# A change to a kernel

A Trainium2 kernel in raw Bass. Each change is traced through the code before it is run; then its result is given, and at the end why.

## The inputs

From the reference program:

~~~python
D_MODEL = 1024
BATCH = 1
SEQ = 512
DEPTH = 1
N_HEADS = 8
HEAD_DIM = 64
ATTN_WIDTH = N_HEADS * HEAD_DIM
MOBA_BLOCK = 256
MOBA_TOPK = 3
Q_CHUNK = 128
POOL_WINDOWS = (2, 4, 8, 16)
N_POOL_GROUPS = len(POOL_WINDOWS)
POOL_WIDTH = D_MODEL // 2
POOL_GROUP_IN = POOL_WIDTH // N_POOL_GROUPS
POOL_GROUP_OUT = D_MODEL // N_POOL_GROUPS
N_BRANCHES = 2
IN_PROJ_WIDTH = 3 * ATTN_WIDTH + POOL_WIDTH + N_BRANCHES * D_MODEL
N_EXPERT_GROUPS = 4
EXPERTS_PER_GROUP = 8
N_EXPERTS = N_EXPERT_GROUPS * EXPERTS_PER_GROUP
TOP_K_INNER = 2
EXPERT_HIDDEN = 256
N_ADA = 6
EPS = 1e-6
kernel_name = "hybrid_moba_pool_hiermoe_adaln"
_drawn_inputs = setup_inputs
def setup_inputs(seed: int = 0) -> dict:
    key = jax.random.key(seed)
    ks = jax.random.split(key, 24)
    f32 = jnp.float32
    L, D = DEPTH, D_MODEL
    def nrm(k, shape, s):
        return jax.random.normal(k, shape, f32) * s
    return {
        "x": nrm(ks[0], (BATCH, SEQ, D), 1.0),
        "c": nrm(ks[1], (BATCH, D), 1.0),
        "w_ada": nrm(ks[2], (L, D, N_ADA * D), 0.5 * D ** -0.5),
        "b_ada": nrm(ks[3], (L, N_ADA * D), 0.01),
        "norm1": 1.0 + nrm(ks[4], (L, D), 0.05),
        "w_in": nrm(ks[5], (L, D, IN_PROJ_WIDTH), D ** -0.5),
        "q_norm": 1.0 + nrm(ks[6], (L, HEAD_DIM), 0.05),
        "k_norm": 1.0 + nrm(ks[7], (L, HEAD_DIM), 0.05),
        "w_attn_up": nrm(ks[8], (L, ATTN_WIDTH, D), ATTN_WIDTH ** -0.5),
        "w_pool": nrm(ks[9], (L, N_POOL_GROUPS, POOL_GROUP_IN, POOL_GROUP_OUT), POOL_GROUP_IN ** -0.5),
        "pool_scale": 1.0 + nrm(ks[10], (L, D), 0.1),
        "w_out": nrm(ks[11], (L, D, D), D ** -0.5),
        "norm2": 1.0 + nrm(ks[12], (L, D), 0.05),
        "w_router_g": nrm(ks[13], (L, D, N_EXPERT_GROUPS), D ** -0.5),
        "b_router_g": nrm(ks[14], (L, N_EXPERT_GROUPS), 0.01),
        "w_router_e": nrm(ks[15], (L, D, N_EXPERTS), D ** -0.5),
        "b_router_e": nrm(ks[16], (L, N_EXPERTS), 0.01),
        "w1": nrm(ks[17], (L, N_EXPERT_GROUPS, EXPERTS_PER_GROUP, D, EXPERT_HIDDEN), D ** -0.5),
        "w3": nrm(ks[18], (L, N_EXPERT_GROUPS, EXPERTS_PER_GROUP, D, EXPERT_HIDDEN), D ** -0.5),
        "w2": nrm(ks[19], (L, N_EXPERT_GROUPS, EXPERTS_PER_GROUP, EXPERT_HIDDEN, D), EXPERT_HIDDEN ** -0.5),
    }
def setup_inputs(seed=0):
    import zlib
    import numpy as np
    out = dict(_drawn_inputs(seed))
    spreads = {}
    factors = {'b_ada': 4.5,
     'norm1': 5.324,
     'q_norm': 8.0,
     'k_norm': 8.0,
     'pool_scale': 3.319,
     'norm2': 3.939,
     'b_router_g': 8.0,
     'b_router_e': 8.0}
    for name, (base, spread) in spreads.items():
        noise = np.random.default_rng([zlib.crc32(name.encode()), seed]).standard_normal(out[name].shape)
        drawn = base * np.exp(spread * noise) if base else spread * noise
        out[name] = __import__('jax').numpy.asarray(drawn.astype(out[name].dtype))
    for name, factor in factors.items():
        out[name] = (out[name] * factor).astype(out[name].dtype)
    return out
~~~

## The kernel

This version passes the check below. Parts that the changes do not touch are left out, as marked.

~~~python
from contextlib import ExitStack
import concourse.bass as bass
from concourse import mybir
F32 = mybir.dt.float32
F32R = mybir.dt.float32r
BF16 = mybir.dt.bfloat16
I32 = mybir.dt.int32
ALU = mybir.AluOpType
ACT = mybir.ActivationFunctionType
AX = mybir.AxisListType
P = 128
T, D = 512, 1024
TT, KT = T // P, D // P
# ... lines 14 to 19 left out
E = NG * EPG
F = 256
FT = F // P
SLOTS = 64
PAIRS = E // 2
MAXB = 2 * T // SLOTS
# ... lines 26 to 28 left out
RING = 6
# ... lines 30 to 32 left out
def hybrid_trunk(nc, x, c, w_ada, b_ada, norm1, w_in, q_norm, k_norm, w_attn_up, w_pool, pool_scale, w_out,
# ... lines 34 to 49 left out
    with ctx:
        def sb(name, shape, dt=F32):
            return ctx.enter_context(nc.sbuf_tensor(name, shape, dt))
        def sem(name):
            return ctx.enter_context(nc.semaphore(name))
        bank = ctx.enter_context(nc.psum_tensor("bank", [P, 8, CH], F32))
        xs = sb("xs", [P, TT, D])
        hT_at = nc.sbuf_base
        hT = sb("hT", [P, KT, T])
        late_at = nc.sbuf_base
        late = sb("late", [P, 2 * 6144])
        g1b = sb("g1b", [P, D])
# ... lines 62 to 66 left out
        acc = sb("acc", [P, 2, D])
        probs = sb("probs", [P, 2, 2, CH])
        ident = sb("ident", [P, P])
# ... lines 70 to 74 left out
        fold = sb("fold", [P, SLOTS])
# ... lines 76 to 89 left out
        gidx = sb("gidx", [P, PAIRS], I32)
        sidx = sb("sidx", [P, PAIRS], I32)
        slotv = sb("slotv", [P, PAIRS, 4])
        iotas = sb("iotas", [P, 128])
        xtab = sb("xtab", [P, MAXB + 1], I32)
# ... lines 95 to 114 left out
        def carve(base, start, *shape):
            n = 1
            for s in shape:
                n *= s
            v = base[:, start:start + n]
            names = "abcd"[:len(shape)]
            if len(shape) == 1:
                return v
            return v.rearrange(f"p ({' '.join(names)}) -> p {' '.join(names)}", **dict(zip(names[1:], shape[1:])))
        AR = arena[:, :]
        OU = late[:, 0:8192]
        MG = late[:, 8192:12288]
        mergedT = MG.rearrange("p (k t) -> p k t", k=KT)
        slot = [carve(AR, 0, 4096), OU[:, 0:4096], OU[:, 4096:8192], carve(AR, 4096, 4096),
                carve(AR, 18432, 4096)]
        qT = carve(AR, 8192, HP, T)
        kT = carve(AR, 10240, HP, T)
        vt = carve(AR, 12288, TT, AW)
        pT = carve(AR, 14336, 4, T)
        attnT = carve(AR, 16384, HP, T)
        sg = carve(AR, 18432, KT, T)
        qn = carve(AR, 22528, 2, AW)
        PT = carve(AR, 22528, 2, 2, TT, P)
# ... lines 138 to 140 left out
        rows = [acc[:, v, 0:CH] for v in range(2)]
# ... lines 142 to 145 left out
        IDX_GROUPS = [range(0, 2), range(2, PAIRS)]
        idx_bank = lambda g: bank[:, (2, 7)[g], :]
        HT = hT[:, :, :].rearrange("p a b -> p (a b)")
        PR = probs[:, :, :, :].rearrange("p a b c -> p (a b c)")
        xg = carve(HT, 0, 2, D)
        xgT = [carve(HT, 3072, KT, P), carve(HT, 2048, KT, P)]
        place = []
        for qs, starts in zip(IDX_GROUPS, ([HT[:, 3072 + 128 * t:] for t in range(TT)],
                                           [PR[:, 1024:], HT[:, 2048:], late[:, 10240:], late[:, 11264:]])):
            e_ = 2 * len(qs)
            place.append([b[:, 0:e_ * SLOTS // 2].bitcast(BF16).rearrange("p (e s) -> p e s", e=e_) for b in starts])
        c32 = carve(PR, 1024, KT, 32)
        vecs = PR[0:32, 1280:1280 + P]
        halves = xv[:, 6:8]
# ... lines 160 to 165 stand in the diff
        iota_s = iotas[:, 0:SLOTS]
        iota_e = iotas[:, 64:64 + E]
        iota_g = iotas[:, 96:96 + NG]
        iota_b = iotas[:, 100:100 + MAXB]
        ring = [AR[:, 6144 * s:6144 * (s + 1)] for s in range(4)] + [late[:, 0:6144], late[:, 6144:12288]]
        w13 = [carve(r, 2048 if s == 1 else 0, 2, KT, F) for s, r in enumerate(ring)]
        w2s = [carve(r, 0 if s == 1 else 4096, FT, D) for s, r in enumerate(ring)]
        yg = carve(AR, 12288, TT, 2, D)
        yHL = nc.alloc_sbuf_tensor_at("y_parts", [P, LAST, 2, D], F32R, offset=arena_at + 4 * 20480)
        spreadT = nc.alloc_sbuf_tensor_at("slot_to_token", [P, LAST, TT, P], F32R, offset=hT_at + 4 * 1024)
        iota_t = HT[:, 0:T]
# ... lines 177 to 180 left out
        RT = acc[:, :, :].rearrange("p a b -> p (a b)")
        def worker(base, size):
            used = [0]
            def take(*shape):
# ... lines 185 to 189 left out
                return carve(base, used[0] - n, *shape)
# ... lines 191 to 197 left out
        tok1, tokg = (work(PAIRS) for _ in range(2))
        work = worker(route[:, :], ROUTE)
        oh1, oh2, rk = (work(TT, E) for _ in range(3))
        cnt = work(E)
# ... lines 202 to 208 stand in the diff
                  ("ada", 2, 1), ("ada", 3, 0), ("ada", 3, 1), ("in", 2), ("in", 3), ("ada", 4, 0), ("in", 6),
                  ("ada", 4, 1), ("in", 7), ("ada", 5, 0), ("in", 4), ("ada", 5, 1), ("in", 5), ("up",),
                  ("out", 0), ("out", 1)]
        SLOT = [0, 1, 2, 3, 0, 1, 2, 4, 2, 4, 0, 1, 0, 0, 1, 1, 0, 0, 1, 1, 0, 1, 2]
        at = {k: n for n, k in enumerate(CHUNKS)}
# ... lines 214 to 230 left out
        silu_ready = sem("silu_ready")
# ... lines 232 to 304 left out
        w13_loaded = [sem(f"w13_loaded{i}") for i in range(RING)]
        w2_loaded = [sem(f"w2_loaded{i}") for i in range(RING)]
        xg_loaded = [sem(f"xg_loaded{i}") for i in range(2)]
        xt_ready = sem("xt_ready")
# ... lines 309 to 316 stand in the diff
        y_drained = sem("y_drained")
        y_stored = [sem(f"y_stored{i}") for i in range(3)]
        yg_loaded = [sem(f"yg_loaded{i}") for i in range(TT)]
# ... lines 320 to 357 left out
        def overflow_count(eng):
            eng.wait_ge(xtab_ready, 1)
            return eng.value_load(xtab[0:1, MAXB:MAXB + 1], min_val=0, max_val=MAXB)
        def overflow_blocks(eng, n, body, before=None, after=None):
            with eng.If(n > 0):
                if before:
                    before()
                with eng.Fori(0, n) as b:
# ... lines 366 to 379 stand in the diff
                + [("cols", 0), ("g2", 0), ("g2", 1)] + [("A", m) for m in range(KT)])
        side_no = {k: n for n, k in enumerate(SIDE)}
# ... lines 382 to 393 left out
        def _(sp):
            sp.dma_start(cols[:, C_, :], c.rearrange("b (p k) -> (b p) k", k=KT)).then_inc(c_loaded, 16)
            for n, k in enumerate(CHUNKS):
# ... lines 397 to 399 left out
                if n >= 4:
# ... lines 401 to 404 left out
                    elif old[0] == "in":
# ... lines 406 to 408 left out
                        elif units <= U_P:
# ... lines 410 to 412 left out
                    elif old in ADA_NOW:
# ... lines 414 to 424 left out
                elif k[0] == "in":
                    src = win_v[:, :, CH * k[1]:CH * (k[1] + 1)]
                    dst = slot[SLOT[n]].rearrange("p (k n) -> p k n", k=KT)
                elif k[0] == "up":
# ... lines 429 to 435 left out
            def load13(e, s):
                sp.dma_start(w13[s][:, 0].rearrange("p k f -> p (k f)"), w1_v[e]).then_inc(w13_loaded[s], 16)
                sp.dma_start(w13[s][:, 1].rearrange("p k f -> p (k f)"), w3_v[e]).then_inc(w13_loaded[s], 16)
# ... lines 439 to 446 stand in the diff
                    load2(e + j, (e + j) % RING)
            load13(0, 0)
            load2(0, 0)
            load13(3, 3)
            load2(3, 3)
            sp.wait_ge(yo_done, TT)
            load13(1, 1)
            load13(4, 4)
            for t in range(TT):
                if t == TT - 1:
                    sp.wait_ge(yo_done, 2 * TT)
                    load2(1, 1)
                sp.wait_ge(xn2_ready, t + 1)
                sp.dma_start(xn2_d[P * t:P * (t + 1), :], xn2[:, t, :]).then_inc(xn2_stored, 16)
            load13(2, 2)
# ... lines 462 to 477 stand in the diff
                for src, dst in ((w1_v, w13[0][:, 0].rearrange("p k f -> p (k f)")),
                                 (w3_v, w13[0][:, 1].rearrange("p k f -> p (k f)")),
# ... lines 480 to 499 left out
            rows_of(y_d, yg_loaded)
            n_over = overflow_count(sp)
            sp.wait_ge(y_done, PAIRS)
            overflow_blocks(sp, n_over, overflow, overflow_zeros, overflow_rows)
            for n in range(2 * TT):
                t, w = n % TT, slice(CH * (n // TT), CH * (n // TT + 1))
# ... lines 506 to 509 left out
        def _(pe):
            mm = nc.tensor.matmul
            def chunk_here(k):
                pe.wait_ge(slot_loaded[slot_of(k)], 16 * turn_of(k))
            def x_transposes(ks, t):
                for k in ks:
                    last = nc.tensor.transpose(bank[:, k, P * t:P * (t + 1)],
                                               xn[:, t, P * k:P * (k + 1)], ident[:, :])
                last.then_inc(xT_ready, 1)
            def unit_half(u, h):
                ch = IN[u // 4]
                w = slot[slot_of(ch)].rearrange("p (k n) -> p k n", k=KT)
                if h == 0:
                    if u >= U_P:
                        pe.wait_ge(wL_ready, u - U_P + 1)
                    elif u == 0:
# ... lines 526 to 529 left out
                for k in range(4 * h, 4 * h + 4):
# ... lines 531 to 536 left out
                    if u < U_K:
                        last = mm(bank[:, u % 2, :], hT[:, k, m:m + P], w[:, k, :], start=k == 0, stop=k == 7)
                        if u == U_K - 1 and k < KT - 1:
                            last.then_inc(hT_used, 1)
                    elif u < U_P:
                        mm(bank[:, u % 2, :], hH[:, k, m:m + P], cH[:, k, :], start=k == 0, stop=False)
                        mm(bank[:, u % 2, :], hH[:, k, m:m + P], cL[:, k, :], start=False, stop=False)
                        last = mm(bank[:, u % 2, :], hL[:, k, m:m + P], cH[:, k, :], start=False, stop=k == 7)
# ... lines 545 to 664 left out
            mm(bank[:, 6, 16:48], vecs, ident[0:32, 0:32], start=True, stop=True).then_inc(vecs_ready, 1)
# ... lines 666 to 704 left out
            def project(t, h):
# ... lines 706 to 709 left out
                for k in range(KT):
# ... lines 711 to 716 left out
                    last = mm(bank[:, n % 2, :], mL[:, k, ts], w_out_high(h, k), start=False, stop=k == KT - 1)
                last.then_inc(yo_done, 1)
            def h2_transposes(t):
# ... lines 720 to 723 left out
                for k in range(KT):
                    last = nc.tensor.transpose(bank[:, 2 + 2 * (t % 2) + k % 2, P * (k // 2):P * (k // 2 + 1)],
                                               xn2[:, t, k:D:KT], ident[:, :])
                last.then_inc(h2T_psum, 1)
            def router(t):
# ... lines 729 to 731 left out
                for k in range(KT):
                    mm(o, h2T[:, t % 2, k, :], wr[:, k, :], start=k == 0, stop=False)
                mm(o, ones[0:1, :], br[:, :], start=False, stop=True).then_inc(logits_ready, 1)
# ... lines 735 to 749 left out
            for t in range(TT):
                for s in range(t):
                    mm(bank[:, 7, 32 * t:32 * (t + 1)], onesb[:, :], maskm[:, s, :], start=s == 0, stop=False)
                mm(bank[:, 7, 32 * t:32 * (t + 1)], lowb[:, :], maskm[:, t, :], start=t == 0, stop=True)
            for s in range(TT):
                last = mm(bank[:, 7, 128:160], onesb[:, :], maskm[:, s, :], start=s == 0, stop=s == TT - 1)
            last.then_inc(rank_ready, 1)
            def slot_sums(g, pairs=None):
                pe.wait_ge(place_ready, g + 1)
                for q in pairs or IDX_GROUPS[g]:
                    for c, rhs in ((0, tokc[:, :, :]), (2, oh2b[:, :, 2 * q:2 * q + 2])):
                        for t in range(TT):
                            e = 2 * (q - IDX_GROUPS[g][0])
                            lhs = place[g][t][:, e:e + 2, :].rearrange("p e s -> p (e s)")
                            last = mm(idx_bank(g)[:, 4 * q + c:4 * q + c + 2], lhs, rhs[:, t, :],
                                      start=t == 0, stop=t == TT - 1)
                    if q >= STORED:
                        i = q - STORED
                        for t in range(TT):
                            e = 2 * (q - IDX_GROUPS[g][0])
                            lhs = place[g][t][:, e:e + 2, :].rearrange("p e s -> p (e s)")
                            last = mm(idx_bank(g)[:, 64 + 6 * i:64 + 6 * i + 6], lhs,
                                      cparts[:, t, 2 * i:2 * i + 2, :].rearrange("p e c -> p (e c)"),
                                      start=t == 0, stop=t == TT - 1)
                if q == IDX_GROUPS[g][-1]:
                    last.then_inc(idx_psum, 1)
            keep_warm(2, 5)
            slot_sums(0)
            keep_warm(7, 5)
            def gather_transposes(q):
                pe.wait_ge(xg_loaded[q % 2], 16 * (q // 2 + 1))
                if q >= 1:
                    pe.wait_ge(xgT_ready, q)
                    pe.wait_ge(xgT_act, q)
                for k in range(KT):
# ... lines 785 to 837 stand in the diff
                    last = mm(bank[:, n, :], spreadT[:, i, t, :], yHL[:, i, part, w],
                              start=i == 0 and part == 0, stop=i == LAST - 1 and part == 1)
                if i == LAST - 1:
                    last.then_inc(spread_done, 1)
            counts = []
# ... lines 843 to 855 stand in the diff
            for n in range(6, 8):
                spread(STORED, n)
            for n in range(2 * TT):
                if n % TT == 0:
                    pe.wait_ge(yL_ready, 2 + n // TT)
                spread(PAIRS - 1, n)
            def overflow(b):
                pe.wait_ge(x_place, b + 1)
                for n in range(2 * TT):
                    mm(bank[0:SLOTS, 0, 0:2], xplace[:, n, :], tokc[:, n % TT, :],
                       start=n == 0, stop=n == 2 * TT - 1)
                for n in range(TT, 2 * TT):
                    last = mm(bank[0:SLOTS, 0, 2:3], xplace[:, n, :], onesb[:, 0:1],
# ... lines 869 to 871 left out
                for k in range(KT):
                    last = nc.tensor.transpose(bank[:, k // 4, P * (k % 4):P * (k % 4 + 1)],
                                               xg[:, 0, k:D:KT], ident[:, :])
# ... lines 875 to 877 left out
                for k in range(KT):
                    r = slice(SLOTS * (k % 2), SLOTS * (k % 2 + 1))
                    last = mm(bank[r, 2, :].rearrange("p (w f) -> p w f", w=2), xgT[0][:, k, 0:SLOTS],
                              w13[0][:, :, k, :], start=k < 2, stop=k >= KT - 2)
                last.then_inc(x_ab, 1)
                pe.wait_ge(x_ab_drained, b + 1)
                for w in range(2):
                    for ft in range(FT):
                        last = mm(bank[:, 4, SLOTS * (2 * w + ft):SLOTS * (2 * w + ft + 1)],
                                  absb[:, 0, F * w + ft:F * (w + 1):FT], fold[:, :], start=True, stop=True)
                last.then_inc(x_st, 1)
                pe.wait_ge(x_hid, b + 1)
                for ft in range(FT):
                    for h in range(2):
                        last = mm(bank[0:SLOTS, 6 + h, :], hid[:, 0, ft, :],
                                  w2s[0][:, ft, CH * h:CH * (h + 1)], start=ft == 0, stop=ft == FT - 1)
                last.then_inc(x_y, 1)
            overflow_blocks(pe, counts[0], overflow)
        @block.scalar
        def _(act):
            sc = nc.scalar
# ... lines 899 to 902 left out
            for h in range(2):
                r = slice(HD * h, HD * (h + 1))
# ... lines 905 to 907 left out
            sc.activation(cth, cols[:, C_, :], ACT.Tanh, scale=0.5).then_inc(cact_ready, 1)
            for t in range(TT):
                act.wait_ge(x_loaded[t], 16)
                sc.activation(xn[:, t, :], xs[:, t, :], ACT.Square, accum_out=st[:, t:t + 1]).then_inc(x_sq, 1)
            for k in range(1, KT, 2):
                act.wait_ge(ab1_ready, 2)
                act.wait_ge(xT_ready, 4 if k < 6 else 8)
                sc.activation(hT[:, k, :], bank[:, k, :], ACT.Identity, bias=ab1[:, 1, k:k + 1],
                              scale=ab1[:, 0, k:k + 1]).then_inc(hT_act, 1)
# ... lines 917 to 936 left out
            def weights_high(u):
# ... lines 938 to 943 left out
                sc.copy(wH[:, u % 2], unit_weights(u)).then_inc(wH_ready, 1)
            for u in range(UNITS):
# ... lines 946 to 948 left out
                if u in (1, U_V - 1):
# ... lines 950 to 954 left out
                    for k in range(KT):
# ... lines 956 to 959 left out
                        sc.copy(cH[:, k, :], w[:, k, :]).then_inc(cH_ready, 1)
                if u == 2:
                    act.wait_ge(hT_dve, 4)
                    act.wait_ge(ada_rows_done, 4)
                    for k in range(KT):
                        sc.copy(hH[:, k, :], hT[:, k, :]).then_inc(hH_ready, 1)
# ... lines 966 to 970 left out
                if u == 0:
                    act.dma_start(g1b[:, :], b_ada[0, 2 * D:3 * D].partition_broadcast(P)).then_inc(g_bias_loaded, 16)
                    act.dma_start(g2b[:, :], b_ada[0, 5 * D:6 * D].partition_broadcast(P)).then_inc(g_bias_loaded, 16)
                if u < U_V:
                    if u >= 1:
                        act.wait_ge(qk_var, u)
                    sc.activation(sqbuf, bank[:, u % 2, :], ACT.Square).then_inc(qk_sq, 1)
                elif u < U_P:
                    sc.copy(vt[:, u - U_V, :], bank[:, u % 2, :]).then_inc(unit_drained_act, 1)
                elif u < U_GP:
                    sc.copy(pT[:, u - U_P, :], bank[:, u % 2, :]).then_inc(unit_drained_act, 1)
                else:
# ... lines 983 to 988 left out
                    sc.activation(sg[:, to, :], bank[:, u % 2, :], ACT.Tanh, scale=0.5).then_inc(unit_drained_act, 1)
                if 0 <= a - 2 < STEPS:
                    attend_out(a - 2)
            def out_weights_high(h, ks):
# ... lines 993 to 995 left out
                for k in ks:
                    sc.copy(w_out_high(h, k), w[:, k, :]).then_inc(oH_ready, 1)
            def merged_high(m):
                act.wait_ge(side_drained, side_no[("A", m)] + 1)
                sc.copy(mH[:, m, :], mergedT[:, m, :]).then_inc(mH_ready, 1)
# ... lines 1001 to 1010 left out
            def square(t):
# ... lines 1012 to 1014 left out
                sc.activation(xn2[:, t, :], xs[:, t, :], ACT.Square,
                              accum_out=st[:, 8 + t:9 + t]).then_inc(x1_sq, 1)
            def modulate(t):
# ... lines 1018 to 1023 left out
                for k in range(1, KT, 2):
                    last = sc.activation(h2T[:, t % 2, k, :],
                                         bank[:, 3 + 2 * (t % 2), P * (k // 2):P * (k // 2 + 1)], ACT.Identity,
                                         bias=ab2[:, 1, k:k + 1], scale=ab2[:, 0, k:k + 1])
# ... lines 1028 to 1034 left out
            sc.activation(gexp, gdif, ACT.Exp).then_inc(exp_out, 1)
            act.wait_ge(exp_in, 2)
            sc.activation(edif, edif, ACT.Exp).then_inc(exp_out, 1)
# ... lines 1038 to 1061 stand in the diff
                sc.copy(yHL[:, i, 0, w], ysb[(STORED + i) % 3][:, w]).then_inc(yH_ready, 1)
            counts = []
            def near_end():
                counts.append(overflow_count(act))
                for h in range(2):
# ... lines 1067 to 1073 stand in the diff
                act.wait_ge(x_ab, b + 1)
                sc.copy(absb[:, 0, :], bank[:, 2, :]).then_inc(x_ab_drained, 1)
                act.wait_ge(x_st, b + 1)
                sc.activation(th[:, 0].rearrange("p f s -> p (f s)"), bank[:, 4, 0:FT * SLOTS],
                              ACT.Tanh, scale=0.5).then_inc(x_th, 1)
            overflow_blocks(act, counts[0], overflow)
        @block.vector
        def _(dve):
# ... lines 1082 to 1087 left out
            def ada(i, steps=range(4)):
# ... lines 1089 to 1098 left out
                for kk in steps:
                    cc = cols[:, C_, 4 * half + kk:4 * half + kk + 1]
                    if half == 0 and kk == 0:
                        ins = v.tensor_scalar(acc[:, b, :], w[:, kk, :], cc, None, ALU.mult)
                    else:
                        ins = v.scalar_tensor_tensor(out=acc[:, b, :], in0=w[:, kk, :], scalar=cc,
                                                     in1=acc[:, b, :], op0=ALU.mult, op1=ALU.add)
# ... lines 1106 to 1110 left out
            v.memset(PR[:, 1024:1280], 0.0)
# ... lines 1112 to 1358 left out
            def one_hot(g, ts):
                qs = IDX_GROUPS[g]
                es, n = slice(2 * qs[0], 2 * qs[-1] + 2), 2 * len(qs)
# ... lines 1362 to 1366 left out
            def indices(g):
                a, b = IDX_GROUPS[g][0], IDX_GROUPS[g][-1] + 1
# ... lines 1369 to 1375 left out
                for x in range(2):
                    r = slice(SLOTS * x, SLOTS * (x + 1))
# ... lines 1378 to 1380 left out
            def weights_of_last():
                es, S = slice(2 * STORED, E), [P, TT, 2 * LAST]
# ... lines 1383 to 1389 left out
            def weights_by_slot():
                for i in range(LAST):
                    for x in range(2):
                        r = slice(SLOTS * x, SLOTS * (x + 1))
                        a = 64 + 6 * i + 3 * x
                        v.tensor_reduce(cws[r, i:i + 1], bank[r, 7, a:a + 3], AX.X, ALU.add)
                v.tensor_copy(toks, tokg[:, STORED:PAIRS])
            one_hot(0, range(TT))
            indices(0)
            one_hot(1, range(0, 2))
# ... lines 1400 to 1424 stand in the diff
                    dve.wait_ge(y_stored[q % 3], 16 * (q // 3))
                for h in range(2):
                    w = slice(CH * h, CH * (h + 1))
                    last = v.tensor_tensor(ysb[q % 3][:, w], bank[:, 6 + h, :], g2b[:, w], ALU.mult)
                last.then_inc(y_drained, 1)
            def drain_last(i):
                q = STORED + i
                dve.wait_ge(y_done, q + 1)
                dve.wait_ge(y_stored[q % 3], 16 * (q // 3))
                for h in range(2):
                    w = slice(CH * h, CH * (h + 1))
# ... lines 1436 to 1441 left out
            def y_low(i, h):
                w = slice(CH * h, CH * (h + 1))
                dve.wait_ge(yH_ready, 2 * i + h + 1)
                last = v.tensor_tensor(yHL[:, i, 1, w], ysb[(STORED + i) % 3][:, w], yHL[:, i, 0, w].bitcast(F32),
                                       ALU.subtract)
                if i == 1 or h == 1:
                    last.then_inc(yL_ready, 1)
            def add_stored(t):
                for j in range(2):
                    last = v.scalar_tensor_tensor(out=xs[:, t, :], in0=yg[:, t, j, :], scalar=cw[:, j, t:t + 1],
                                                  in1=xs[:, t, :], op0=ALU.mult, op1=ALU.add)
                    link(last)
                return last
# ... lines 1455 to 1479 stand in the diff
            dve.wait_ge(exp_out, 2)
            link(v.tensor_scalar(best1, edif, 1.0, None, ALU.add))
            link(v.reciprocal(best1, best1))
            link(v.tensor_tensor(cw[:, 0, :], best1, gsum, ALU.mult))
            link(v.tensor_tensor(cw[:, 1, :], cw[:, 0, :], edif, ALU.mult))
# ... lines 1485 to 1490 stand in the diff
                link(v.tensor_scalar(nx[0], cnt, float(SLOTS), None, ALU.is_gt))
                for m in range(2, T // SLOTS):
                    link(v.scalar_tensor_tensor(out=nx[0], in0=cnt, scalar=float(SLOTS * m), in1=nx[0],
# ... lines 1494 to 1502 left out
                for h in range(2):
                    half = incl[:, E // 2 * h:E // 2 * (h + 1)]
                    S = [P, E // 2, MAXB]
                    link(v.tensor_tensor(xcmp, bc(half, S, 2), iota_b.unsqueeze(1).broadcast_to(S), ALU.is_le))
                    link(v.tensor_reduce(xsum[:, h, :], xcmp.rearrange("p e b -> p b e"), AX.X, ALU.add))
                link(v.tensor_tensor(xsum[:, 0, :], xsum[:, 0, :], xsum[:, 1, :], ALU.add))
                link(v.tensor_scalar(xsum[:, 0, :], xsum[:, 0, :], float(E - 1), None, ALU.min))
                v.tensor_copy(xtab[:, 0:MAXB], xsum[:, 0, :])
                link(v.tensor_copy(xtab[:, MAXB:MAXB + 1], incl[:, E - 1:E]))
# ... lines 1512 to 1521 left out
                link(v.tensor_tensor(rk, rk, e64.unsqueeze(1).broadcast_to(S32), ALU.add))
                link(v.tensor_tensor(rk, rk, xem, ALU.add))
# ... lines 1524 to 1531 stand in the diff
            for h in range(2):
                y_low(1, h)
            for n in range(2 * TT):
                t, w = n % TT, slice(CH * (n // TT), CH * (n // TT + 1))
                dve.wait_ge(spread_done, n + 1)
                v.tensor_tensor(xs[:, t, w], bank[:, n, :], xs[:, t, w], ALU.add).then_inc(out_ready, 1)
            def overflow(b):
# ... lines 1539 to 1546 left out
                r = slice(0, SLOTS)
# ... lines 1548 to 1563 left out
                for k in range(KT):
                    last = v.tensor_scalar(xgT[0][:, k, 0:SLOTS], bank[:, k // 4, P * (k % 4):P * (k % 4) + SLOTS],
# ... lines 1566 to 1568 left out
                v.scalar_tensor_tensor(out=sl[:, 0].rearrange("p f s -> p (f s)"),
                                       in0=th[:, 0].rearrange("p f s -> p (f s)"), scalar=1.0,
                                       in1=bank[:, 4, 0:FT * SLOTS], op0=ALU.add, op1=ALU.mult).then_inc(x_silu, 1)
                dve.wait_ge(x_silu, b + 1)
                v.scalar_tensor_tensor(out=hid[:, 0].rearrange("p f s -> p (f s)"),
                                       in0=sl[:, 0].rearrange("p f s -> p (f s)"), scalar=0.5,
                                       in1=bank[:, 4, FT * SLOTS:2 * FT * SLOTS], op0=ALU.mult,
                                       op1=ALU.mult).then_inc(x_hid, 1)
                dve.wait_ge(x_y, b + 1)
                for h in range(2):
                    w = slice(CH * h, CH * (h + 1))
# ... lines 1580 to 1584 left out
            def overflow_rows():
                dve.wait_ge(out_ready, 2 * TT)
                dve.wait_ge(y2_loaded, 16 * TT)
                for t in range(TT):
                    add_stored(t)
                    v.tensor_copy(xv[:, 7:8], xbase[:, :]).then_inc(x_added, 1)
            overflow_blocks(dve, counts[0], overflow, overflow_zeros, overflow_rows)
        @block.gpsimd
        def _(pool):
# ... lines 1594 to 1680 left out
            for q in range(STORED + 5):
                if q >= 5:
                    if q == 5:
                        pool.wait_ge(sidx_ready, len(IDX_GROUPS))
# ... lines 1685 to 1694 left out
                if q == PAIRS - 1:
                    pool.wait_ge(xt_ready, PAIRS - 1)
# ... lines 1697 to 1714 left out
def kernel(**inputs):
# ... lines 1716 to 1721 left out
    for name in _INS:
        a = _np.ascontiguousarray(inputs[name])
        arrays[f"in_{name}_dram"] = a
        args.append(nc.dram_tensor(f"in_{name}_dram", a.shape, _mybir.dt.from_np(a.dtype), kind="ExternalInput").ap())
    args.append(nc.dram_tensor("out_0_dram", (1, T, D), F32, kind="ExternalOutput").ap())
# ... lines 1727 to 1729 left out
~~~

## The check

Each version is built for the chip and then run in the instruction-level simulator with its race detector on. The run must end, and the outputs must be finite and agree with the reference within bounds. A version can fail by a data race, a semaphore race, a deadlock, NaN or inf, wrong values, a read of memory that it has not written, or a refusal by the build. The simulator fills memory that was never written with NaN and refuses most reads of bytes that still belong to an earlier tile.

## Change 1, to the kernel above

~~~diff
--- before.py
+++ after.py
@@ -160,6 +160,8 @@
         mod_rows = route[:, 0:CH]
         mod_cols = cols[:, 10:12, :]
         absb = carve(PR, 0, 2, CH)
+        hs = carve(g1b[:, :], 0, 2, F)
+        hidT = carve(g1b[:, :], 512, 2, FT, P)
         th = carve(g1b[:, :], 0, 2, FT, SLOTS)
         sl = carve(g1b[:, :], 256, 2, FT, SLOTS)
         hid = carve(g1b[:, :], 512, 2, FT, SLOTS)
@@ -202,7 +204,7 @@
         nx = [work(E) for _ in range(3)]
         xsum = st[:, 0:2 * MAXB].rearrange("p (h b) -> p h b", h=2)
         posf = work(2, TT)
-        xcmp = carve(g1b[:, :], 768, E // 2, MAXB)
+        xcmp = carve(PR, 0, E // 2, MAXB)
         xem = wr[:, :, :].rearrange("p k n -> p (k n)")[:, 0:TT * E].rearrange("p (t e) -> p t e", t=TT)
         ysb = [carve(PR, 1024, D), carve(RT, 0, D), carve(RT, D, D)]
         CHUNKS = [("ada", 1, 0), ("ada", 1, 1), ("ada", 0, 0), ("ada", 0, 1), ("in", 0), ("in", 1), ("ada", 2, 0),
@@ -309,8 +311,8 @@
         xgT_ready = sem("xgT_ready")
         xgT_act = sem("xgT_act")
         ab_done = sem("ab_done")
-        ab_drained = sem("ab_drained")
-        st_done = sem("st_done")
+        hs_ready = sem("hs_ready")
+        hT_done = sem("hT_done")
         th_ready = sem("th_ready")
         hid_ready = sem("hid_ready")
         y_done = sem("y_done")
@@ -366,14 +368,13 @@
                     body(b)
                 if after:
                     after()
-        def all_experts(step, before_last=None, near_end=None):
-            for n in range(E):
-                if n == E - RING and before_last:
+        def all_pairs(step, before_last=None, near_end=None):
+            for q in range(PAIRS):
+                if q == PAIRS - RING // 2 and before_last:
                     before_last()
-                if n == E - 1 and near_end:
+                if q == PAIRS - 1 and near_end:
                     near_end()
-                step(n)
-        ROWS_AT = {1: 1, 2: 2, **{n: (n + 3) // 2 for n in range(3, E - 4, 2)}}
+                step(q)
         xplace = MG.bitcast(BF16)[:, 0:2 * TT * SLOTS].rearrange("p (n s) -> p n s", s=SLOTS)
         block = ctx.enter_context(nc.Block())
         SIDE = ([("g1", 0), ("g1", 1), ("cols", 1)] + [("B", m) for m in range(KT)]
@@ -439,8 +440,8 @@
             def load2(e, s):
                 sp.dma_start(w2s[s].rearrange("p k n -> p (k n)"), w2_v[e]).then_inc(w2_loaded[s], 16)
             def load_pair(e):
+                sp.wait_ge(ab_done, e // 2 + 1 - RING // 2)
                 for j in range(2):
-                    sp.wait_ge(ab_done, e + j + 1 - RING)
                     load13(e + j, (e + j) % RING)
                 sp.wait_ge(y_done, e // 2 + 1 - RING // 2)
                 for j in range(2):
@@ -462,16 +463,9 @@
             load2(2, 2)
             load2(4, 4)
             load13(5, 5)
-            sp.wait_ge(ab_done, 1)
-            load13(RING, 0)
             sp.wait_ge(idx_psum, 2)
             load2(5, 5)
-            sp.wait_ge(ab_done, 2)
-            load13(RING + 1, 1)
-            sp.wait_ge(y_done, 1)
-            load2(RING, 0)
-            load2(RING + 1, 1)
-            for e in range(RING + 2, E, 2):
+            for e in range(RING, E, 2):
                 load_pair(e)
             def overflow(b):
                 e = sp.value_load(xtab[0:1, bass.ds(b, 1)], min_val=0, max_val=E - 1)
@@ -785,53 +779,55 @@
                     last = nc.tensor.transpose(bank[:, k // 4, P * (k % 4):P * (k % 4 + 1)],
                                                xg[:, q % 2, k:D:KT], ident[:, :])
                 last.then_inc(xt_ready, 1)
-            def gate_up(n):
-                s = n % RING
-                pe.wait_ge(w13_loaded[s], 32 * (n // RING + 1))
-                if n % 2 == 0:
-                    pe.wait_ge(xgT_ready, n // 2 + 1)
-                    pe.wait_ge(xgT_act, n // 2 + 1)
-                if n >= 2:
-                    pe.wait_ge(ab_drained, n - 1)
+            def gate_up(q):
+                slots = [(2 * q + x) % RING for x in range(2)]
+                for s in slots:
+                    pe.wait_ge(w13_loaded[s], 32 * (2 * q // RING + 1))
+                pe.wait_ge(xgT_ready, q + 1)
+                pe.wait_ge(xgT_act, q + 1)
+                if q >= 2:
+                    pe.wait_ge(hs_ready, q - 1)
                 for k in range(KT):
-                    r = slice(SLOTS * (k % 2), SLOTS * (k % 2 + 1))
-                    last = mm(bank[r, 2 + n % 2, :].rearrange("p (w f) -> p w f", w=2),
-                              xgT[n // 2 % 2][:, k, SLOTS * (n % 2):SLOTS * (n % 2 + 1)],
-                              w13[s][:, :, k, :], start=k < 2, stop=k >= KT - 2)
-                    if n == 1 and k in (1, 3, 5):
-                        slot_sums(1, IDX_GROUPS[1][5 * (k // 2):5 * (k // 2) + 5])
+                    for x, s in enumerate(slots):
+                        last = mm(bank[SLOTS * x:SLOTS * (x + 1), 2 + q % 2, :].rearrange("p (w f) -> p w f", w=2),
+                                  xgT[q % 2][:, k, SLOTS * x:SLOTS * (x + 1)], w13[s][:, :, k, :],
+                                  start=k == 0, stop=k == KT - 1)
+                    if q == 0 and k == 2:
+                        gather_transposes(1)
+                    if q == 0 and k in (3, 5, 6):
+                        i = 5 * ((k - 3) // 2 + k // 6)
+                        slot_sums(1, IDX_GROUPS[1][i:i + 5])
+                    if q >= 1 and k == 3:
+                        hidden_transposes(q - 1)
                 last.then_inc(ab_done, 1)
-            def fold_halves(n):
-                pe.wait_ge(ab_drained, n + 1)
-                if n >= 2:
-                    pe.wait_ge(hid_ready, n - 1)
-                for w in range(2):
-                    for ft in range(FT):
-                        last = mm(bank[:, 4 + n % 2, SLOTS * (2 * w + ft):SLOTS * (2 * w + ft + 1)],
-                                  absb[:, n % 2, F * w + ft:F * (w + 1):FT], fold[:, :], start=True, stop=True)
-                last.then_inc(st_done, 1)
-            def down(n):
-                q = n // 2
-                slots = (n % RING, (n + 1) % RING)
-                pe.wait_ge(hid_ready, n + 2)
+            def hidden_transposes(q):
+                pe.wait_ge(hs_ready, q + 1)
+                if q >= 2:
+                    pe.wait_ge(hid_ready, q - 1)
+                for ft in range(FT):
+                    last = nc.tensor.transpose(bank[:, 4 + q % 2, P * ft:P * (ft + 1)], hs[:, q % 2, ft:F:FT],
+                                               ident[:, :])
+                last.then_inc(hT_done, 1)
+            def down(q):
+                slots = [(2 * q + x) % RING for x in range(2)]
+                pe.wait_ge(hid_ready, q + 1)
                 for s in slots:
-                    pe.wait_ge(w2_loaded[s], 16 * (n // RING + 1))
-                if n >= 2:
+                    pe.wait_ge(w2_loaded[s], 16 * (2 * q // RING + 1))
+                if q >= 1:
                     pe.wait_ge(y_drained, q)
                 for ft in range(FT):
                     for h in range(2):
                         for x, s in enumerate(slots):
-                            last = mm(bank[SLOTS * x:SLOTS * (x + 1), 6 + h, :], hid[:, x, ft, :],
+                            last = mm(bank[SLOTS * x:SLOTS * (x + 1), 6 + h, :],
+                                      hidT[:, q % 2, ft, SLOTS * x:SLOTS * (x + 1)],
                                       w2s[s][:, ft, CH * h:CH * (h + 1)], start=ft == 0, stop=ft == FT - 1)
                 last.then_inc(y_done, 1)
-            def step(n):
-                if n >= 1:
-                    fold_halves(n - 1)
-                gate_up(n)
-                if n % 2 == 0 and n >= 2:
-                    down(n - 2)
-                if n in ROWS_AT:
-                    gather_transposes(ROWS_AT[n])
+            def step(q):
+                gate_up(q)
+                if 1 <= q < PAIRS - 1:
+                    gather_transposes(q + 1)
+                if q >= 1:
+                    down(q - 1)
             def spread(q, n):
                 i, t, w = q - STORED, n % TT, slice(CH * (n // TT), CH * (n // TT + 1))
                 for part in range(2):
@@ -843,13 +839,13 @@
             pe.wait_ge(idx_ready, 1)
             gather_transposes(0)
             keep_warm(2, 5)
-            all_experts(step, near_end=lambda: counts.append(overflow_count(pe)))
-            fold_halves(E - 1)
+            all_pairs(step, near_end=lambda: counts.append(overflow_count(pe)))
             pe.wait_ge(spreadT_ready, 1)
+            hidden_transposes(PAIRS - 1)
             pe.wait_ge(yL_ready, 1)
             for n in range(4):
                 spread(STORED, n)
-            down(E - 2)
+            down(PAIRS - 1)
             for n in range(4, 6):
                 spread(STORED, n)
             pe.wait_ge(y_last, 2)
@@ -1038,24 +1034,30 @@
             def modulate_gathered(q):
                 act.wait_ge(xt_ready, q + 1)
                 if q >= 2:
-                    act.wait_ge(ab_done, 2 * q - 2)
+                    act.wait_ge(ab_done, q - 1)
                 for k in range(KT // 2, KT):
                     last = sc.activation(xgT[q % 2][:, k, :], bank[:, 1, P * (k % 4):P * (k % 4 + 1)], ACT.Identity,
                                          bias=ab2[:, 1, k:k + 1], scale=ab2[:, 0, k:k + 1])
                 last.then_inc(xgT_act, 1)
-            def step(n):
-                b = n % 2
-                act.wait_ge(ab_done, n + 1)
-                if n >= 2:
-                    act.wait_ge(st_done, n - 1)
-                sc.copy(absb[:, b, :], bank[:, 2 + b, :]).then_inc(ab_drained, 1)
-                if n in ROWS_AT:
-                    modulate_gathered(ROWS_AT[n])
-                act.wait_ge(st_done, n + 1)
-                if n >= 2:
-                    act.wait_ge(hid_ready, n - 1)
-                sc.activation(th[:, b].rearrange("p f s -> p (f s)"), bank[:, 4 + b, 0:FT * SLOTS],
-                              ACT.Tanh, scale=0.5).then_inc(th_ready, 1)
+            def hidden_tanh(q):
+                act.wait_ge(ab_done, q + 1)
+                if q >= 2:
+                    act.wait_ge(hT_done, q - 1)
+                sc.activation(hs[:, q % 2, :], bank[:, 2 + q % 2, 0:F], ACT.Tanh, scale=0.5).then_inc(th_ready, 1)
+            def hidden_copy(q):
+                act.wait_ge(hT_done, q + 1)
+                if q >= 2:
+                    act.wait_ge(y_done, q - 1)
+                sc.copy(hidT[:, q % 2].rearrange("p f s -> p (f s)"),
+                        bank[:, 4 + q % 2, 0:FT * P]).then_inc(hid_ready, 1)
+            def step(q):
+                if q == 0:
+                    modulate_gathered(1)
+                else:
+                    hidden_copy(q - 1)
+                hidden_tanh(q)
+                if 1 <= q < PAIRS - 1:
+                    modulate_gathered(q + 1)
             def y_high(i, h):
                 w = slice(CH * h, CH * (h + 1))
                 act.wait_ge(*((y_drained, STORED + 1) if i == 0 else (y_last, h + 1)))
@@ -1067,7 +1069,9 @@
                     y_high(0, h)
             act.wait_ge(yo_drained, 2 * TT)
             modulate_gathered(0)
-            all_experts(step, near_end=near_end)
+            all_pairs(step)
+            hidden_copy(PAIRS - 1)
+            near_end()
             for h in range(2):
                 y_high(1, h)
             def overflow(b):
@@ -1400,25 +1404,19 @@
             def modulate_gathered(q):
                 dve.wait_ge(xt_ready, q + 1)
                 if q >= 2:
-                    dve.wait_ge(ab_done, 2 * q - 2)
+                    dve.wait_ge(ab_done, q - 1)
                 for k in range(KT // 2):
                     last = v.tensor_scalar(xgT[q % 2][:, k, :], bank[:, k // 4, P * (k % 4):P * (k % 4 + 1)],
                                            ab2[:, 0, k:k + 1], ab2[:, 1, k:k + 1], ALU.mult, ALU.add)
                 last.then_inc(xgT_ready, 1)
-            def hidden(n):
-                b = n % 2
-                dve.wait_ge(th_ready, n + 1)
-                if n >= 2:
-                    dve.wait_ge(y_done, n // 2)
-                v.scalar_tensor_tensor(out=sl[:, b].rearrange("p f s -> p (f s)"),
-                                       in0=th[:, b].rearrange("p f s -> p (f s)"), scalar=1.0,
-                                       in1=bank[:, 4 + b, 0:FT * SLOTS], op0=ALU.add,
-                                       op1=ALU.mult).then_inc(silu_ready, 1)
-                dve.wait_ge(silu_ready, n + 1)
-                v.scalar_tensor_tensor(out=hid[:, b].rearrange("p f s -> p (f s)"),
-                                       in0=sl[:, b].rearrange("p f s -> p (f s)"), scalar=0.5,
-                                       in1=bank[:, 4 + b, FT * SLOTS:2 * FT * SLOTS], op0=ALU.mult,
-                                       op1=ALU.mult).then_inc(hid_ready, 1)
+            def hidden(q):
+                b = q % 2
+                dve.wait_ge(th_ready, q + 1)
+                v.scalar_tensor_tensor(out=hs[:, b, :], in0=hs[:, b, :], scalar=1.0, in1=bank[:, 2 + b, 0:F],
+                                       op0=ALU.add, op1=ALU.mult).then_inc(silu_ready, 1)
+                dve.wait_ge(silu_ready, q + 1)
+                v.scalar_tensor_tensor(out=hs[:, b, :], in0=hs[:, b, :], scalar=0.5, in1=bank[:, 2 + b, F:2 * F],
+                                       op0=ALU.mult, op1=ALU.mult).then_inc(hs_ready, 1)
             def drain_y(q):
                 dve.wait_ge(y_done, q + 1)
                 if q >= 3:
@@ -1455,25 +1453,19 @@
             counts = []
             def near_end():
                 counts.append(overflow_count(dve))
-                for h in range(2):
-                    y_low(0, h)
                 dve.wait_ge(tok_iota, 1)
                 for i in range(LAST):
                     last = v.tensor_scalar(spreadT[:, i].rearrange("p t q -> p (t q)"), iota_t, toks[:, i:i + 1], None,
                                            ALU.is_equal)
                 last.then_inc(spreadT_ready, 1)
-                dve.wait_ge(yg_loaded[0], 16)
-                add_stored(0)
-                dve.wait_ge(yg_loaded[1], 16)
-                add_stored(1)
-            def step(n):
-                if n == E - 2:
+            def step(q):
+                hidden(q)
+                if 1 <= q < PAIRS - 1:
+                    modulate_gathered(q + 1)
+                if 1 <= q < PAIRS - 1:
+                    drain_y(q - 1)
+                elif q == PAIRS - 1:
                     drain_last(0)
-                elif n % 2 == 0 and n >= 2:
-                    drain_y(n // 2 - 1)
-                if n in ROWS_AT:
-                    modulate_gathered(ROWS_AT[n])
-                hidden(n)
             dve.wait_ge(exp_out, 1)
             link(v.tensor_reduce(gsum, gexp, AX.X, ALU.add))
             link(v.reciprocal(gsum, gsum))
@@ -1485,6 +1477,7 @@
             weights_of_last()
             modulate_gathered(0)
             one_hot(1, range(2, TT))
+            modulate_gathered(1)
             indices(1)
             weights_by_slot()
             def overflow_counts():
@@ -1524,8 +1517,10 @@
                 for j, oh in enumerate((oh1, oh2)):
                     link(v.tensor_tensor(xem, rk, oh, ALU.mult))
                     link(v.tensor_reduce(posf[:, j, :], xem, AX.X, ALU.add))
-            all_experts(step, overflow_counts, near_end)
-            for t in range(2, TT):
+            all_pairs(step, overflow_counts, near_end)
+            for h in range(2):
+                y_low(0, h)
+            for t in range(TT):
                 dve.wait_ge(yg_loaded[t], 16)
                 add_stored(t)
             drain_last(1)
~~~

### Trace

1. The hunks, in order.
 - Aliases: adds `hs` (g1b 0:512) and `hidT` (g1b 512:1024).
 - `xcmp` moves from g1b 768 to PR 0:256.
 - Semaphores: `ab_drained` and `st_done` go; `hs_ready` and `hT_done` come.
 - `all_experts` (32 steps) becomes `all_pairs` (16 steps); `ROWS_AT` goes.
 - SP: `load_pair` waits on `ab_done` per pair; the hand-written loads of experts 6 and 7 go into the loop.
 - PE: `gate_up` takes a pair into bank 2 + q%2, both experts side by side. `gather_transposes(1)`, `slot_sums(1, ...)` and `hidden_transposes(q-1)` are called inside its k loop. `fold_halves` goes; `hidden_transposes` uses bank 4 + q%2; `down` reads `hidT`.
 - PE tail: the order of the last transposes, spreads and `down`.
 - ACT: `hidden_tanh`, `hidden_copy` and a new step; `near_end` after the loop.
 - DVE: `hidden` on `hs`; the y steps move; `modulate_gathered(1)` goes between `one_hot(1, range(2, TT))` and `indices(1)`.

2. Ring loads. With RING 6, pair q uses slots (2q)%6 and the next one. For e = 6, `sp.wait_ge(ab_done, e // 2 + 1 - RING // 2)` asks for 1, so pair 0 has finished with slots 0 and 1. For e = 30 it asks for 13, pair 12, whose slots are 0 and 1, as are pair 15's. `y_done` has the same numbers. PE waits `32 * (2 * q // RING + 1)`: 32 for q = 0..2, 64 for q = 3, 192 for q = 15. 2q is even, so both slots have the same turn. These waits agree.

3. Does the interleaving in `gate_up` break accumulation? Expert x writes partitions 64x to 64x+63, two whole quadrants. The Trainium skill's PSUM page says that a first matmul clears bits over the bank in the quadrants it writes, so two groups in different quadrants are independent. The calls in between write banks 0/1, 7 and 4/5, not 2/3. This closes.

4. `hs` and `hidT`. Tanh of q waits `hT_done` of q-1, meaning pair q-2 has been transposed, before rewriting `hs[:, q % 2]`. `gate_up(q)` waits `hs_ready` of q-1, so the bank of pair q-2 has been read by ACT and DVE. `hidden_copy(q)` waits `y_done` of q-1, and `hidden_transposes(q)` waits `hid_ready` of q-1. At q = 2 each of them asks for 1. DVE's in-place second operation waits on `silu_ready`, so its read of the first result is ordered. These close.

5. `xcmp` at PR 0:256. E//2 * MAXB = 16 * 16 = 256 floats. It runs before step 13 of DVE. The printed users of PR 0:1024 are `probs` earlier and `absb`, now read only in the overflow path, whose count DVE itself produces after `xcmp`. `ysb[0]` and `place[1][0]` start at 1024. No overlap.

6. The first trip of `gate_up(0)`. For k = 0, 1, 2 the pair matmuls are issued, then `gather_transposes(1)`. It waits `xg_loaded[1]` at 16, `xgT_ready` at 1 and `xgT_act` at 1, writes banks 0 and 1, and does `last.then_inc(xt_ready, 1)`, bringing it to 2. After that, at k = 3, 5, 6, i = 5 * ((k - 3) // 2 + k // 6) is 0, 5, 10, so `slot_sums(1, ...)` covers pairs 2..6, 7..11 and 12..15. All fourteen pairs are covered.
 Could this deadlock? Row block 1 belongs to index group 0, whose indices precede; `place_ready` 2 comes from DVE's `one_hot(1, range(2, TT))`, before DVE's wait for `xt_ready` 2. No cycle shows.

7. What do those slot sums read? `lhs = place[g][t][:, e:e + 2, :]`. For g = 1 the starts are `PR[:, 1024:]`, `HT[:, 2048:]`, `late[:, 10240:]`, `late[:, 11264:]`. The group has 14 pairs, e_ = 28, and `e_ * SLOTS // 2` is 896 floats, so `place[1][1]` is HT 2048:2944, with pair 2 + j in HT 2048 + 64j onward. SP's `load2(5, 5)` into late 10240:12288 waits `idx_psum` 2, so that alias is guarded.

8. Who else writes HT 2048:2944? `xgT = [carve(HT, 3072, KT, P), carve(HT, 2048, KT, P)]` puts `xgT[1]` at HT 2048:3072. `modulate_gathered(1)` fills it: DVE for k 0..3, HT 2048:2560; ACT for k 4..7, HT 2560:3072. Thirty-two bit writes thus cover all of `place[1][1]`.
 Is a write of `xgT[1]` held until the slot sums have read? DVE's sequence is `modulate_gathered(0)`, `one_hot(1, range(2, TT))`, `modulate_gathered(1)`, and the last waits only `dve.wait_ge(xt_ready, q + 1)`, which is 2. ACT's `step(0)` begins with `modulate_gathered(1)`, again waiting only `xt_ready` 2; the `ab_done` wait is for q >= 2.
 In the code before the change, `gather_transposes(1)` was called after `gate_up(1)`, whose loop held the slot sums. `xt_ready` 2 then came from a PE instruction later than those matmuls. Matmuls finish in program order (TensorE page), so that wait protected `place[1][1]`.
 Now `xt_ready` reaches 2 before the first matmul of `slot_sums(1)` is issued. The signal that the sums are done is `idx_psum` 2, incremented at k = 6; neither `modulate_gathered(1)` waits on it.

9. Does another path order them? PE's `slot_sums` waits `place_ready`, which orders it after DVE's one-hot writes but not before DVE's next instructions. `indices(1)` comes after `modulate_gathered(1)` on the DVE queue, so whatever it waits for cannot hold back the earlier write. On ACT, `modulate_gathered(1)` precedes `hidden_tanh(0)`, so its `ab_done` wait is also too late. `gate_up(1)` waits `xgT_ready` 2, which protects its reads of `xgT[1]`, not the one-hots.
 PE reads HT 2048:2944 as weights over the fourteen pairs while DVE and ACT overwrite it. The two accesses have no wait between them on any schedule. If the write lands first, the one-hot bits are replaced by halves of activations, and the group 1 slot indices are wrong as well.

10. Remaining places. Bank 7: `down(0)` writes it after `hid_ready` 1, which follows DVE's `hidden(0)`, itself after `indices(1)` and `weights_by_slot()`. Tail: `drain_y` runs for 0..13 and `drain_last(0)` in step 15, so `y_drained` can reach 15 for ACT's `y_high(0)`. DVE sets `spreadT_ready` in `near_end` before step 15, and PE waits for it after its loop; `hidden_copy(15)` comes before ACT's `near_end`. No cycle shows. The pool's waits are partly left out and are not judged.

11. Weighing. The ring, the PSUM groups, the `hs`/`hidT` reuse and the tail counts close. The unordered pair is DVE's and ACT's writes of `xgT[1]` against PE's reads of `place[1][1]` in `slot_sums(1)`, in the very first pair step, and present on every schedule. With the race detector on it should be reported before any wrong index shows in the output. The forecast is a data race.

Verdict before the run: it fails with a data race (chance of passing: 3 in 100).

### Result

The version failed with a data race.

~~~text
RaceCondition: Single-core race (core 0)
READ(hT) without proper synchronization with prior op WRITE(hT) which is DVE instruction #379, but this READ is only synchronized with DVE instructions through #378.
Prior Instruction I-4428 : DVE TensorScalarPtr wait:S[xt_ready]>=2 out=[dt.float32@hT_set+2048:[[4096, 128], [1, 128]]] in=[dt.float32@bank_set:[[4096, 128], [1, 128]], dt.float32@ab2_set:[[16, 128], [1, 1]], dt.float32@ab2_set+8:[[16, 128], [1, 1]]] op0=AluOpType.mult reverse0=False op1=AluOpType.add reverse1=False apply_transpose=False is_tensor_scalar_addr=False is_scalar_tensor_tensor=False is_tensor_tensor_scan=False negate_second_output=False 
Current Instruction I-2054 :  PE Matmult out=[dt.float32@bank_set+3592:[[4096, 128], [1, 2]]] in=[dt.bfloat16@tokc_set+2:[[8, 128], [1, 2]], dt.bfloat16@hT_set+4096:[[8192, 128], [1, 128]]] start_tensor_calc=False stop_tensor_calc=False tile_size=(128, 128) tile_position=(0, 0) 
~~~

## Trying a fix

Step 8 found it: DVE #379 writes `xgT[1]` at float 2048 after `xt_ready` 2; PE reads bf16 4096, `place[1][1]`, into bank element 3592 (bank 7, column 8, pair 2). Both `modulate_gathered(1)` calls must wait for the last group 1 sum, `idx_psum` 2; ACT shares the fault.

~~~diff
--- before.py
+++ after.py
@@ -1036,4 +1036,6 @@
                 if q >= 2:
                     act.wait_ge(ab_done, q - 1)
+                elif q == 1:
+                    act.wait_ge(idx_psum, 2)
                 for k in range(KT // 2, KT):
                     last = sc.activation(xgT[q % 2][:, k, :], bank[:, 1, P * (k % 4):P * (k % 4 + 1)], ACT.Identity,
@@ -1406,4 +1408,6 @@
                 if q >= 2:
                     dve.wait_ge(ab_done, q - 1)
+                elif q == 1:
+                    dve.wait_ge(idx_psum, 2)
                 for k in range(KT // 2):
                     last = v.tensor_scalar(xgT[q % 2][:, k, :], bank[:, k // 4, P * (k % 4):P * (k % 4 + 1)],
~~~

PE adds the second `idx_psum` increment to its last group 1 matmul, so both halves of `xgT[1]` follow every one-hot read. No cycle arises: those sums need only `place_ready` 2, issued before the DVE wait, and `xgT_ready` 2 is first needed by `gate_up(1)`. All printed pipeline and tail counts still close. The remaining risk is a second fault hidden by the first, likely in a left-out Pool or SP wait. Chance of passing: 83 in 100.

The patched version passed the check.

The pass confirms that both waits on `idx_psum` 2 cure the fault in the simulator; the patched version was not run on a chip, and neither hunk was tested alone. The forecast's "need only `place_ready` 2" is false: the sums also stand behind `xgT_ready` 1, `xgT_act` 1, `xg_loaded[1]` and two `w13_loaded` waits. Given up is the overlap of `modulate_gathered(1)` with the group 1 sums. Calling `gather_transposes(1)` after the last `slot_sums` call at k == 6 is another place, which was not tried. The suspected left-out fault did not show.

## Why change 1 failed

A wait on another queue's increment does not order a write after reads issued later on that queue; those need some other path that orders them before the write. That is the queue order that step 8 draws on. Before the change the transposes of pair 1 followed `gate_up(1)`, which held the sums, so `xt_ready` 2 implied them. A chip is exposed to it too: the Trainium skill's overview calls unsynchronised access to the same memory a real hazard.

The trace in hindsight. The forecast was right. Steps 8 and 9 decided it, and both hold. The failing run settles the DVE write against the PE read. The ACT half of `xgT[1]`, HT 2560:3072, is not named by the message; the printed lines give it the same fault over 2560:2944. Step 10 left the pool's waits unjudged, and `drain_last`'s increments and the body of `one_hot` stand on left-out lines; the patched version's pass shows no fault there.

To carry over. When a producer is moved ahead of another reader on the same queue, check every buffer that its semaphore releases for writing, aliases included, against the reads it used to follow.
